# A change to a kernel

A Trainium2 kernel in raw Bass. Each change is traced through the code before it is run; then its result is given, and at the end why.

## The inputs

From the reference program:

~~~python
D_MODEL = 1024
BATCH = 1
SEQ = 1024
DEPTH = 1
GRID_W = 64
CTX_LEN = 256
D_MIX = D_MODEL
HG_WIDTH = D_MIX // 2
HG_HEAD_DIM = 128
HG_HEADS = HG_WIDTH // HG_HEAD_DIM
HG_EXPAND = 128
HG_KDIM = HG_HEADS * HG_EXPAND
POOL_WIDTH = D_MIX - HG_WIDTH
POOL_WINDOWS = (2, 4, 8, 16)
POOL_GROUP = POOL_WIDTH // len(POOL_WINDOWS)
IN_COLS = 2 * HG_KDIM + HG_KDIM + 2 * HG_WIDTH + POOL_WIDTH
CHUNK = 64
N_EXPERTS = 32
TOP_K = 4
D_FF = D_MODEL
SWIGLU_LIMIT = 7.0
SWIGLU_ALPHA = 1.702
MOE_BLOCK = 128
EPS = 1e-6
kernel_name = "hybrid_hgrn2_pool_moe_dit_block"
_drawn_inputs = setup_inputs
def setup_inputs(seed: int = 0) -> dict:
    key = jax.random.key(seed)
    ks = jax.random.split(key, 26)
    L, D, E, F = DEPTH, D_MODEL, N_EXPERTS, D_FF
    nrm = lambda k, s, sc: jax.random.normal(k, s, jnp.float32) * sc
    return {
        "x": nrm(ks[0], (BATCH, SEQ, D), 1.0),
        "c": nrm(ks[1], (BATCH, D), 1.0),
        "ctx": nrm(ks[2], (BATCH, CTX_LEN, D), 1.0),
        "c_ctx": nrm(ks[3], (D,), 1.0),
        "w_ada": nrm(ks[4], (L, D, 6 * D), 0.5 / math.sqrt(D)),
        "b_ada": nrm(ks[5], (L, 6 * D), 0.02),
        "g_pre_mix": 1.0 + nrm(ks[6], (L, D), 0.02),
        "g_post_mix": 1.0 + nrm(ks[7], (L, D), 0.02),
        "g_pre_ffn": 1.0 + nrm(ks[8], (L, D), 0.02),
        "g_post_ffn": 1.0 + nrm(ks[9], (L, D), 0.02),
        "w_in": nrm(ks[10], (L, D, IN_COLS), 1.0 / math.sqrt(D)),
        "w_out": nrm(ks[11], (L, D_MIX, D), 1.0 / math.sqrt(D_MIX)),
        "hgrn_lb_logits": nrm(ks[12], (L + 1, 2, HG_KDIM), 0.1),
        "hgrn_norm": 1.0 + nrm(ks[13], (L, HG_WIDTH), 0.02),
        "pool_w": nrm(ks[14], (L, len(POOL_WINDOWS), POOL_GROUP, POOL_GROUP), 1.0 / math.sqrt(POOL_GROUP)),
        "pool_scale": 1.0 + nrm(ks[15], (L, POOL_WIDTH), 0.1),
        "w_router": nrm(ks[16], (L, D, E), 1.0 / math.sqrt(D)),
        "b_router": nrm(ks[17], (L, E), 0.01),
        "w_gate": nrm(ks[18], (L, E, D, F), 1.0 / math.sqrt(D)),
        "b_gate": nrm(ks[19], (L, E, F), 0.01),
        "w_up": nrm(ks[20], (L, E, D, F), 1.0 / math.sqrt(D)),
        "b_up": nrm(ks[21], (L, E, F), 0.01),
        "w_down": nrm(ks[22], (L, E, F, D), 1.0 / math.sqrt(F)),
        "b_down": nrm(ks[23], (L, E, D), 0.01),
    }
def setup_inputs(seed=0):
    import zlib
    import numpy as np
    out = dict(_drawn_inputs(seed))
    spreads = {}
    factors = {'ctx': 6.955,
     'c_ctx': 8.0,
     'g_pre_mix': 3.838,
     'g_post_mix': 3.349,
     'g_post_ffn': 8.0,
     'hgrn_lb_logits': 8.0,
     'hgrn_norm': 5.713,
     'b_router': 3.001,
     'b_gate': 8.0,
     'b_up': 8.0,
     'b_down': 8.0}
    for name, (base, spread) in spreads.items():
        noise = np.random.default_rng([zlib.crc32(name.encode()), seed]).standard_normal(out[name].shape)
        drawn = base * np.exp(spread * noise) if base else spread * noise
        out[name] = __import__('jax').numpy.asarray(drawn.astype(out[name].dtype))
    for name, factor in factors.items():
        out[name] = (out[name] * factor).astype(out[name].dtype)
    return out
~~~

## The kernel

This version passes the check below. Parts that the changes do not touch are left out, as marked.

~~~python
import itertools
from contextlib import ExitStack
import concourse.bass as bass
from concourse import mybir
ALU = mybir.AluOpType
ACT = mybir.ActivationFunctionType
AX_X = mybir.AxisListType.X
F32 = mybir.dt.float32
BF16 = mybir.dt.bfloat16
U32 = mybir.dt.uint32
I32 = mybir.dt.int32
P = 128
# ... lines 13 to 21 left out
BLOCK = 128
GROUP = 32
GROUPS = BLOCK // GROUP
def hybrid_block_kernel(nc, x, c, ctx_tok, c_ctx, w_ada, b_ada, g_pre_mix, g_post_mix, g_pre_ffn,
                        g_post_ffn, w_in, w_out, lb_logits, hgrn_norm, pool_w, pool_scale, w_router,
                        b_router, w_gate, b_gate, w_up, b_up, w_down, b_down, out):
    SEQ, D = x.shape[1], x.shape[2]
    CTX = ctx_tok.shape[1]
    KT = D // P
    TL, TC = SEQ // P, CTX // P
    NT, TOK = TL + TC, SEQ + CTX
    HG = hgrn_norm.shape[1]
    HEADS = HG // P
    NE = w_router.shape[2]
    GRID_H = SEQ // GRID_W
    NG = len(WINDOWS)
    HALF, QUARTER = D // 2, D // 4
    ITEMS = NE + TOP_K * SEQ // BLOCK - 1
    NTAB = ITEMS + 5
    NCOL = NE * SEQ // GROUP
    QW = 256
    NQ = D // QW
    with ExitStack() as st:
        def sem(name):
            return st.enter_context(nc.semaphore(name))
        def region(lo, hi):
            at = [16512 + int(lo * KIB)]
            def take(name, *shape, dt=F32, parts=P):
                n = 2 if dt == BF16 else 4
                for s in shape:
                    n *= s
                t = nc.alloc_sbuf_tensor_at(name, [parts, *shape], dt, offset=at[0])
                at[0] += (n + 31) // 32 * 32
                assert at[0] <= 16512 + hi * KIB, name
                return t
            return take
        ps = st.enter_context(nc.psum_tensor("ps", [P, 8, 512], F32))
        xn_dram = nc.dram_tensor("xn_rows", [SEQ + GROUP, D], F32).ap()
        y_dram = nc.dram_tensor("y_rows", [SEQ + GROUP, D], F32).ap()
# ... lines 61 to 67 stand in the diff
        box = [region(48, 56)("box0", 2048), region(132, 140)("box1", 2048)]
        r = region(141, 165)
        ring = [r(f"w_ring{s}", KT, QW) for s in range(3)]
        r = region(108, 140)
        ring += [r(f"w_first{s}", KT, QW) for s in range(4)]
        r = region(165, 189)
        ring += [r(f"w_first{s}", KT, QW) for s in range(4, 7)]
        diag_t = region(141, 149)("diag_t", 2 * KT, P)
        r = region(64, 108)
        x_all, junk = r("x_all", NT, D), r("junk", D)
        r = region(72, 108)
        Q2 = r("q_dirs", 2, SEQ)
# ... lines 80 to 82 left out
        q_s, o_tok = r("q_sig", SEQ), r("o_tok", TL, P)
        r = region(108, 132)
# ... lines 85 to 87 left out
        q_raw = r("q_raw", SEQ)
        r = region(165, 191)
        states = [r("s_fwd", TL + 1, P), r("s_bwd", TL + 1, P)]
        k_mix = r("k_mix", SEQ)
        kT_sb = [k_mix[:, 0:512], k_mix[:, 512:1024]]
        att, v_tok, sig_g = r("att", TL, P), r("v_tok", NT, P), r("sig_g", TL, P)
        pw_sb = region(191, 193)("pw_sb", NG, P)
        wo_sb = region(0, 32)("w_out", KT, D)
        x1 = region(108, 140)("x1", TL, D)
        r = region(141, 165)
        hx2T = [r("hx2T0", KT, P), r("hx2T1", KT, P)]
        xn_t = [r("xn0", D), r("xn1", D)]
        gain = [None, r("gain_ffn", D)]
        gain[0] = r("gain_mix", D)
        bias_rows = region(185, 187)("bias_rows", 2, QUARTER)
        biasT = region(191, 193)("bias_t", 2 * KT, NE)
        wide_t = region(177, 181)("wide_t", D)
        b_dn = region(173, 177)("b_dn", D, parts=NE)
        wT = region(161, 165)("wT", TL, P, parts=NE)
        r = region(149, 157)
        y0_sb = [r(f"y0_{b}", HALF) for b in range(4)]
# ... lines 109 to 114 stand in the diff
        int_last, int_n = r("int_last", NE, dt=I32), r("int_n", 8, dt=I32)
        tab_v, tab_c, tab_q = r("tab_v", NTAB), r("tab_c", NTAB), r("tab_q", NTAB)
        cnt, end_e, is_it = r("cnt", NE), r("end_e", NE), r("is_it", NE)
        by_e = r("by_e", 3, NE)
        of_it, tab_it, first_it = r("of_it", 3), r("tab_it", 3), r("first_it", 2)
        tab_diag = r("tab_diag", 3, NTAB)
        r = region(165, 173)
# ... lines 122 to 125 left out
        r = region(187, 189)
        top_v, top_f = r("top_v", TL, 8), r("top_f", TL, TOP_K)
        top_i, w_sum = r("top_i", TL, 8, dt=U32), r("w_sum", TL)
        w_route = r("w_route", TL, TOP_K)
        w_j = r("w_j", TOP_K, NE)
        r = region(189, 191)
        many, of_e = r("many", NE, TL), r("of_e", 3, NE)
        slot_at, slot_row = r("slot_at", TL, TOP_K, dt=U32), r("slot_row", TL, TOP_K, 2, dt=I32)
        mask_f, pos_f = r("mask_f", NE), r("pos_f", TOP_K)
        r = region(0, 64)
        w_gu = r("w_gu_e", 2, KT, D)
        w_dn = region(72, 104)("w_down_e", KT, D)
        y_all = region(0, 32)("y_all", TL, D)
# ... lines 139 to 145 stand in the diff
        r = region(189, 191)
        cnt_l, cnt_t = r("cnt_l", GRID_W), r("cnt_t", GRID_W)
        r = region(193, 206.84375)
        masks = r("masks", LEVELS, P)
        ident, ones, vecT = r("ident", P), r("ones", P), r("vecT", 120)
# ... lines 151 to 154 left out
        ssq, rs_v, rs_s, rs_t, rstd = (r(n, 40) for n in ("ssq", "rs_v", "rs_s", "rs_t", "rstd"))
        wr_sb, br_sb = r("wr_sb", KT, NE), r("br_sb", NE, parts=1)
        cnt_c, cnt_r = r("cnt_c", NG, GRID_W), r("cnt_r", NG, GRID_H)
        iota_e, upper_bf, ones_bf = r("iota_e", NE), r("upper_bf", P, dt=BF16), r("ones_bf", P, dt=BF16)
        upper_f = r("upper_f", P)
# ... lines 160 to 167 stand in the diff
        V_BADA, V_GPM, V_GQM, V_GPF, V_GQF, V_C, V_CC = 0, 48, 56, 64, 72, 80, 88
        V_NORM, V_SCALE, V_LB = 96, 100, 104
        chunks, units, homes = [], [], []
        def chunk(parts, new_units, home):
            for u in new_units:
# ... lines 173 to 292 left out
        vec_in, x_in, misc_in = sem("vec_in"), [sem(f"x_in{k}") for k in range(3)], sem("misc_in")
        ring_in = [sem(f"ring_in{s}") for s in range(len(ring))]
        consts, passed = sem("consts"), sem("passed")
        pool_chain, dve_chain, act_chain = sem("pool_chain"), sem("dve_chain"), sem("act_chain")
        vec_psum, vec_sb, cond_sig, cond_ready, lb_ready = (
            sem(n) for n in ("vec_psum", "vec_sb", "cond_sig", "cond_ready", "lb_ready"))
        lb_diff = sem("lb_diff")
        ada_psum, mod_ready = sem("ada_psum"), sem("mod_ready")
        sq_done, var_ready, root_ready = sem("sq_done"), sem("var_ready"), sem("root_ready")
        xn_ready = sem("xn_ready")
        xt0_psum, xt0_act, xt0_dve = sem("xt0_psum"), sem("xt0_act"), sem("xt0_dve")
        hx_act, hx_dve = sem("hx_act"), sem("hx_dve")
        proj_psum, proj_evac = sem("proj_psum"), sem("proj_evac")
        qk_ready, mix_keys, lev_psum, lev_put = (sem(n) for n in ("qk_ready", "mix_keys", "lev_psum", "lev_put"))
        diag_psum, diag_put = sem("diag_psum"), sem("diag_put")
        kT_psum, kT_ready, u_psum, state_ready = sem("kT_psum"), sem("kT_ready"), sem("u_psum"), sem("state_ready")
        o_psum, o_ready = sem("o_psum"), sem("o_ready")
        box_used = sem("box_used")
        gated = sem("gated")
        wo_in, x1_in, brow_in = sem("wo_in"), sem("x1_in"), sem("brow_in")
        diag_ready, fm_ready, zeros_set = sem("diag_ready"), sem("fm_ready"), sem("zeros_set")
        yx_psum, yx_used, xn2_ready, xt2_psum, xt2_ready = (
            sem(n) for n in ("yx_psum", "yx_used", "xn2_ready", "xt2_psum", "xt2_ready"))
        xn2_out, y_in = [sem(f"xn2_out{k}") for k in range(2)], [sem(f"y_in{t}") for t in range(TL)]
        logit_psum = sem("logit_psum")
        top_diff, top_exp, mask_ready, cum_ready, pos_psum = (
            sem(n) for n in ("top_diff", "top_exp", "mask_ready", "cum_ready", "pos_psum"))
        diag_tab, tab_psum, tables, logit_read = (sem(n) for n in ("diag_tab", "tab_psum", "tables", "logit_read"))
        gu_in, dn_in = [[sem(f"{m}_in{k}") for k in range(KT)] for m in ("gu", "dn")]
        slot_read, slots_found, slots_begun, slots_put, slots_in = (
            sem(n) for n in ("slot_read", "slots_found", "slots_begun", "slots_put", "slots_in"))
        gidx_made, sidx_made = sem("gidx_made"), sem("sidx_made")
        xg_in, xr_ready, xT_ready = sem("xg_in"), sem("xr_ready"), sem("xT_ready")
        gu_used, gate_ready, gu_evac, sig_ready = (sem(n) for n in ("gu_used", "gate_ready", "gu_evac", "sig_ready"))
        hT_ready, d_used, yr_ready = sem("hT_ready"), sem("d_used"), sem("yr_ready")
        w_full_ready, wT_psum, wT_ready, y0_psum, y0_ready = (
            sem(n) for n in ("w_full_ready", "wT_psum", "wT_ready", "y0_psum", "y0_ready"))
        b_dn_in, y0_out = sem("b_dn_in"), [sem(f"y0_out{b}") for b in range(len(y0_sb))]
        y_added = sem("y_added")
        fin_sq, fin_scaled, fin_dve, fin_pool, out_done = (
            sem(n) for n in ("fin_sq", "fin_scaled", "fin_dve", "fin_pool", "out_done"))
        Y_ZERO = 1
# ... lines 335 to 344 left out
        def item_expert(eng, m):
            if isinstance(m, int) and m == 0:
                return 0
            return eng.value_load(int_e[0:1, bass.ds(m, 1)], min_val=0, max_val=NE - 1)
        def item_size(eng, m):
            return eng.value_load(int_v[0:1, bass.ds(m, 1)], min_val=0, max_val=GROUPS - 1)
        def item_column(eng, m):
            return eng.value_load(int_c[0:1, bass.ds(m, 1)], min_val=0, max_val=NCOL - GROUPS)
        def item_pair(eng, m):
            return eng.value_load(int_q[0:1, bass.ds(m, 1)], min_val=0, max_val=16 * NE + 15)
        def last_item_of(eng, e):
            return eng.value_load(int_last[0:1, bass.ds(e, 1)], min_val=0, max_val=ITEMS - 1)
        def rows_of(w, e, k):
            return w[bass.ds(e, 1), :, k, :].rearrange("o p n -> p (o n)")
        def apart(eng):
            eng.sem_inc(passed, 1)
# ... lines 361 to 366 left out
        def _(sp):
            def ring_load(n):
                at = 0
                for w, col, width in chunks[n][0]:
                    sp.dma_start(ring[homes[n]][:, :, at:at + width],
                                 cols(w)[:, :, col:col + width]).then_inc(ring_in[homes[n]], 16)
                    at += width
            for k, (t0, nt, _) in enumerate(XPARTS):
                src = x[0] if t0 < TL else ctx_tok[0]
                lo = t0 % TL * P
                sp.dma_start(x_all[:, t0:t0 + nt, :], src[lo:lo + nt * P, :].rearrange("(t p) d -> p t d", p=P)
# ... lines 378 to 382 left out
            for n in range(KT):
                sp.dma_start(wr_sb[n % 4 * GROUP:(n % 4 + 1) * GROUP, n // 4:KT:2, :],
                             w_router[0, n * P:(n + 1) * P, :].rearrange("(q f) e -> f q e", f=GROUP)
                             ).then_inc(misc_in, 16)
            sp.dma_start(br_sb[:], b_router).then_inc(misc_in, 16)
            sp.wait_ge(consts, 3)
            sp.dma_start(pw_sb[:], pool_w[0].rearrange("g c d -> c g d")).then_inc(misc_in, 16)
            for n in range(KT + 2, len(chunks)):
                chunk_is_used(sp, chunk_before(n))
                ring_load(n)
            sp.wait_ge(proj_psum, last_hx)
            for k in range(KT):
                sp.dma_start(wo_sb[:, k, :], w_out[0, k * P:(k + 1) * P, :]).then_inc(wo_in, 16)
            sp.wait_ge(qk_ready, 16 * (HEADS - 1) + 2)
            sp.wait_ge(diag_psum, 2 * HEADS)
            sp.wait_ge(box_used, NG)
            sp.dma_start(x1[:], x[0].rearrange("(t p) d -> p t d", p=P)).then_inc(x1_in, 16)
            sp.wait_ge(o_psum, 2 * HEADS)
            for m, b in enumerate((b_gate, b_up)):
                rows = b[0].rearrange("e (b j f) -> j e b f", j=4, f=GROUP)
                for j in range(4):
                    sp.dma_start(bias_rows[j * NE:(j + 1) * NE, m, :].rearrange("e (b f) -> e b f", f=GROUP),
                                 rows[j]).then_inc(brow_in, 16)
            sp.wait_ge(gated, 2 * HEADS)
            for k in range(KT):
                sp.dma_start(w_dn[:, k, :], W_DOWN[0, :, k, :]).then_inc(dn_in[k], 16)
            for t in range(TL):
                sp.wait_ge(xn2_ready, t + 1)
                sp.dma_start(xn_dram[t * P:(t + 1) * P, :], xn_t[t % 2][:]).then_inc(xn2_out[t % 2], 16)
            sp.wait_ge(yx_psum, TL)
            sp.dma_start(b_dn[:], b_down[0]).then_inc(b_dn_in, 16)
            for k in range(KT):
                sp.dma_start(w_gu[:, 0, k, :], W_GATE[0, :, k, :]).then_inc(gu_in[k], 16)
                sp.dma_start(w_gu[:, 1, k, :], W_UP[0, :, k, :]).then_inc(gu_in[k], 16)
            sp.wait_ge(slots_put, 16 * TL * TOP_K)
            for j in range(4):
                sp.dma_start(slot_tab[j * GROUP:(j + 1) * GROUP].rearrange("i c v -> i (c v)"), slot_rows
                             ).then_inc(slots_in, 16)
            sp.wait_ge(tables, 1)
            n_last = last_item(sp)
            with sp.Fori(0, NE - 1) as e:
                last = last_item_of(sp, e)
                for k in range(KT):
# ... lines 426 to 432 stand in the diff
                if t in FIN_POOL:
                    sp.wait_ge(fin_pool, FIN_POOL.index(t) + 1)
                else:
                    sp.wait_ge(fin_dve, sum(u not in FIN_POOL for u in range(t + 1)))
                sp.dma_start(out[0, t * P:(t + 1) * P, :], x1[:, t, :]).then_inc(out_done, 16)
            sp.wait_ge(out_done, 16 * TL)
        @block.gpsimd
        def _(pool):
            count = [0]
            def link(ins):
                count[0] += 1
                ins.then_inc(pool_chain, 1)
                pool.wait_ge(pool_chain, count[0])
            G = nc.gpsimd
            G.memset(box[0][:], 0.0).then_inc(zeros_set, 1)
            link(G.memset(ident[:], 0.0))
            G.affine_select(out=ident[:], in_=ident[:], compare_op=ALU.not_equal, fill=1.0, base=0,
                            pattern=[[-1, P]], channel_multiplier=1).then_inc(consts, 1)
            link(G.memset(row_sel[:], 0.0))
            for s in range(2):
                for j in range(4):
                    link(G.affine_select(out=row_sel[:, s:s + 1], in_=row_sel[:, s:s + 1], compare_op=ALU.not_equal,
                                         fill=1.0, base=-(32 * j + s), pattern=[[0, 1]], channel_multiplier=1))
            pool.sem_inc(consts, 1)
            link(G.memset(ones[:], 1.0))
            link(G.memset(masks[:], 1.0))
            for lv in range(LEVELS):
# ... lines 460 to 462 left out
                for d in range(2):
                    lo = h * d
                    link(G.affine_select(out=m[:, :, 1 - d, :], in_=m[:, :, 1 - d, :], compare_op=ALU.is_ge, fill=0.0,
                                         base=-lo, pattern=[[-2 * h, nb], [0, h]], channel_multiplier=1))
                    link(G.affine_select(out=m[:, :, 1 - d, :], in_=m[:, :, 1 - d, :], compare_op=ALU.is_ge, fill=0.0,
                                         base=lo + h - 1, pattern=[[2 * h, nb], [0, h]], channel_multiplier=-1))
            link(G.memset(upper_f[:], 1.0))
            link(G.affine_select(out=upper_f[:], in_=upper_f[:], compare_op=ALU.is_gt, fill=0.0, base=0,
                                 pattern=[[1, P]], channel_multiplier=-1))
            G.tensor_copy(upper_bf[:], upper_f[:])
            link(G.tensor_copy(ones_bf[:], ones[:]))
            for n, tabl in ((GRID_W, cnt_c), (GRID_H, cnt_r)):
                link(G.iota(cnt_t[:, 0:n], pattern=[[1, n]], base=0, channel_multiplier=0,
                            allow_small_or_imprecise_dtypes=True))
                for g, w in enumerate(WINDOWS):
                    link(G.tensor_scalar(tabl[:, g, :], cnt_t[:, 0:n], float(w // 2), float(n), ALU.add, ALU.min))
                    link(G.tensor_scalar(cnt_l[:, 0:n], cnt_t[:, 0:n], float(-(w // 2)), 0.0, ALU.add, ALU.max))
                    link(G.tensor_tensor(tabl[:, g, :], tabl[:, g, :], cnt_l[:, 0:n], ALU.subtract))
            G.iota(iota_e[:], pattern=[[1, NE]], base=0, channel_multiplier=0, allow_small_or_imprecise_dtypes=True)
            G.iota(slot_const[:, :, 0], pattern=[[0, TL]], base=0, channel_multiplier=1,
                   allow_small_or_imprecise_dtypes=True)
            G.iota(slot_const[:, :, 1], pattern=[[P, TL]], base=0, channel_multiplier=0,
# ... lines 485 to 496 stand in the diff
            pool.sem_inc(consts, 1)
            pool.wait_ge(zeros_set, 1)
            pool.wait_ge(mod_ready, 1)
            pool.dma_start(y_dram[SEQ:SEQ + GROUP, :], box[0][0:GROUP, 0:D]).then_inc(y_added, 16)
            pool.dma_start(xn_dram[SEQ:SEQ + GROUP, :], box[0][0:GROUP, 0:D]).then_inc(slots_begun, 16)
            pool.dma_start(slot_rows, box[0][0:GROUP, 0:2 * NCOL].bitcast(I32)).then_inc(slots_begun, 16)
            pool.wait_ge(slots_begun, 32)
            def put_slots(t):
                pool.wait_ge(slots_found, t + 1)
                for j in range(TOP_K):
                    G.indirect_dma_start(slot_dram, bass.IndirectOffsetOnAxis(ap=slot_at[:, t, j:j + 1], axis=0),
                                         slot_row[:, t, j, :], None).then_inc(slots_put, 16)
            def spread_weights(t):
                link(G.tensor_tensor(w_j[:], oh_j[:, t], slot_row[:, t, :, 1:2].bitcast(F32).to_broadcast([P, TOP_K, NE]),
                                     ALU.mult))
                link(G.tensor_tensor(w_j[:, 0:2, :], w_j[:, 0:2, :], w_j[:, 2:4, :], ALU.add))
                G.tensor_tensor(w_full[:, t, :], w_j[:, 0, :], w_j[:, 1, :], ALU.add).then_inc(w_full_ready, 1)
                pool.wait_ge(w_full_ready, t + 1)
            for t in range(TL):
                put_slots(t)
                spread_weights(t)
            for k in range(2):
                pool.wait_ge(xn2_out[k], 16 * TL // 2)
# ... lines 520 to 565 stand in the diff
                G.tensor_tensor(x1[:, t, :], x1[:, t, :], y_all[:, t, :], ALU.add).then_inc(fin_pool, 1)
        @block.scalar
        def _(act):
            A = nc.scalar
            count = [0]
            def link(ins):
                count[0] += 1
                ins.then_inc(act_chain, 1)
                act.wait_ge(act_chain, count[0])
            def root(n, lo, hi):
                act.wait_ge(var_ready, n + 1)
                A.activation(rs_s[:, lo:hi], rs_v[:, lo:hi], ACT.Sqrt).then_inc(root_ready, 1)
# ... lines 578 to 585 left out
            A.activation(sigc[:], vecT[:, V_C:V_C + 2 * KT], ACT.Sigmoid).then_inc(cond_sig, 1)
            act.wait_ge(lb_diff, 1)
            A.activation(lbT[:, 0, :], lbd[:], ACT.Sigmoid)
            A.activation(lbT[:, 1, :], lbd[:], ACT.Sigmoid, scale=-1.0).then_inc(lb_ready, 1)
            def evacuate(us):
                for ui in us:
# ... lines 592 to 594 left out
                    if kind == "a":
# ... lines 596 to 598 left out
                        A.copy(ada_rows[:, ai % 2, :], b[:, 0:QW]).then_inc(proj_evac, 1)
                    elif kind == "v":
# ... lines 601 to 603 left out
                        if t < TL:
                            A.copy(v_tok[:, t, :], b[:, 0:P])
                            A.activation(sig_g[:, t, :], b[:, P:2 * P], ACT.Sigmoid).then_inc(proj_evac, 1)
                        else:
                            A.copy(v_tok[:, t, :], b[:, 0:P]).then_inc(proj_evac, 1)
                    elif kind == "f":
# ... lines 610 to 612 left out
                        lo, hi = ((0, 512), (512, SEQ), (SEQ, TOK))[part]
                        A.activation(sig_f[d][:, lo:hi], b[:, 0:hi - lo], ACT.Sigmoid)
                        A.activation(sig_k[d][:, lo:hi], b[:, 0:hi - lo], ACT.Sigmoid, scale=-1.0
                                     ).then_inc(proj_evac, 1)
                    elif kind == "q":
# ... lines 618 to 620 left out
                        A.activation(q_s[:, part * 512:part * 512 + 512], b, ACT.Sigmoid)
                        A.copy(q_raw[:, part * 512:part * 512 + 512], b).then_inc(proj_evac, 1)
                    elif kind == "u":
                        g, part = a[:2]
                        A.copy(mixT[:, HEADS + g, part * 512:part * 512 + 512], b).then_inc(proj_evac, 1)
                    elif kind == "p":
                        g, half = a[:2]
                        A.activation(mixT[:, HEADS + g, half * 512:half * 512 + 512], b, ACT.Copy,
                                     scale=vecT[:, V_SCALE + g:V_SCALE + g + 1]).then_inc(proj_evac, 1)
                    elif kind == "t":
# ... lines 631 to 633 left out
                        A.activation(mixT[:, h, half * 512:half * 512 + 512], b, ACT.Copy,
                                     scale=vecT[:, V_NORM + h:V_NORM + h + 1]).then_inc(proj_evac, 1)
                    elif kind == "gain":
                        k, half = a[:2]
                        A.copy(gain[k][:, half * HALF:(half + 1) * HALF], b).then_inc(proj_evac, 1)
            def squares(k):
                t0, nt, _ = XPARTS[k]
                act.wait_ge(x_in[k], 16)
                for t in range(t0, t0 + nt):
                    ins = A.activation(junk[:], x_all[:, t, :], ACT.Square, accum_out=ssq[:, t:t + 1])
# ... lines 644 to 647 left out
            def turned(part):
                for g in X_ACT:
# ... lines 650 to 653 left out
                    A.copy(hxT[:, k, t0 * P:(t0 + nt) * P], ps[:, 3 + g % 4, 0:nt * P]).then_inc(xt0_act, 1)
# ... lines 655 to 665 left out
            for g in range(0, len(XGROUPS), 2):
                k, t0, nt, s = XGROUPS[g]
                cs = slice(t0 * P, (t0 + nt) * P)
                A.activation(hxT[:, k, cs], hxT[:, k, cs], ACT.Identity, bias=mod[:, k, s:s + 1],
                             scale=A1[:, k, s:s + 1]).then_inc(hx_act, 1)
            act.wait_ge(xt0_psum, len(XGROUPS))
            evacuate(range(n_ada_first, window[0]))
            def mix_of_keys(h, lv):
# ... lines 674 to 677 left out
                for d in range(2):
                    last = A.copy(k_mix[:].rearrange("p (b two j) -> p b two j", two=2, j=w)[:, :, d, :],
                                  Kd[d][:, 0:SEQ].rearrange("p (b two j) -> p b two j", two=2, j=w)[:, :, d, :])
                last.then_inc(mix_keys, 1)
            for h in range(HEADS):
# ... lines 683 to 690 left out
                for j, (d, lo, hi) in enumerate(BATCHES):
# ... lines 692 to 694 left out
                    A.copy(kT_sb[j % 2][:, 0:(hi - lo) * P], ps[:, 5, 0:(hi - lo) * P]).then_inc(kT_ready, 1)
                    evacuate(head_units[h][LEVELS + j])
                for half in range(2):
                    act.wait_ge(o_psum, 2 * h + half + 1)
                    for k in range(4):
                        ch = 4 * half + k
                        link(A.activation(o_junk[:], ps[:, 5 + half, k * P:(k + 1) * P], ACT.Square,
                                          accum_out=ssq[:, h * TL + ch:h * TL + ch + 1]))
                    A.copy(o_tok[:, 4 * half:4 * half + 4, :],
# ... lines 704 to 706 left out
            def transposed_tile(t):
# ... lines 708 to 712 left out
                for k in range(KT):
                    last = A.activation(hx2T[t % 2][:, k, :], ps[:, 5 + k // 4, (k % 4) * P:(k % 4 + 1) * P],
                                        ACT.Identity, bias=fm_q[:, 1, k:k + 1], scale=fm_q[:, 0, k:k + 1])
                last.then_inc(xt2_ready, 1)
            def exponents(t):
                act.wait_ge(top_diff, t + 1)
                A.activation(w_route[:, t, :], w_route[:, t, :], ACT.Exp, accum_out=w_sum[:, t:t + 1]
                             ).then_inc(top_exp, 1)
            for t in range(TL):
                b = YX_BANK[t % 2]
                act.wait_ge(yx_psum, t + 1)
                A.activation(wide_t[:], ps[:, b:b + 2, :].rearrange("p a n -> p (a n)"), ACT.Square,
# ... lines 725 to 732 left out
                A.activation(xn_t[t % 2][:], x1[:, t, :], ACT.Square, accum_out=ssq[:, 0:1]).then_inc(sq_done, 1)
                root(ROOT_YX + 1 + 2 * t, 0, 1)
                if t >= 3:
                    exponents(t - 3)
                    A.activation(rs_s[:, 39:40], ones[:, 0:1], ACT.Sqrt)
# ... lines 738 to 740 left out
            def weights_turned(t0, nt):
                act.wait_ge(wT_psum, t0 + nt)
                A.copy(wT[:, t0:t0 + nt, :], ps[0:NE, 6 + t0 // 4, 0:nt * P].rearrange("p (t s) -> p t s", s=P)
                       ).then_inc(wT_ready, nt)
            def first_rows(t):
                for h in range(2):
# ... lines 747 to 751 left out
                    A.copy(y0_sb[b][:], ps[:, Y0_BANK[n % 4], :]).then_inc(y0_ready, 1)
                    act.wait_ge(y0_ready, n + 1)
                    act.dma_start(y_dram[t * P:(t + 1) * P, h * HALF:(h + 1) * HALF], y0_sb[b][:]
# ... lines 755 to 763 left out
            def rows_scaled(m):
                act.wait_ge(xr_ready, m + 1)
                if not (isinstance(m, int) and m < 1):
                    act.wait_ge(gu_used, m * KT)
                    apart(act)
                for k in range(KT):
                    last = A.activation(xT[:, k, :].rearrange("p (g i) -> p g i", i=GROUP), xr[:, :, k, :],
                                        ACT.Identity, bias=fm[:, 1, k:k + 1], scale=fm[:, 0, k:k + 1])
                last.then_inc(xT_ready, 1)
            def sigmoid(m):
                act.wait_ge(gate_ready, m + 1)
                A.activation(sig_t[:].rearrange("p g b i -> p g (b i)"),
                             guT[:, :, 0].rearrange("p g b i -> p g (b i)"), ACT.Sigmoid, scale=SWIGLU_ALPHA
                             ).then_inc(sig_ready, 1)
# ... lines 778 to 789 stand in the diff
            n_last = last_item(act)
            rows_scaled(0)
            rows_scaled(1)
            sigmoid(0)
            rows_begun(act, range(2, 4))
            with act.Fori(0, n_last) as i:
# ... lines 796 to 802 left out
            weighted_rows(n_last)
            A.activation(rs_s[:, 0:1], rs_v[:, 0:1], ACT.Sqrt)
            for g, (lo, hi) in enumerate(FIN):
                for t in range(lo, hi):
                    act.wait_ge(y_in[t], 16)
                    A.activation(wide_t[:], y_all[:, t, :], ACT.Square, accum_out=ssq[:, t:t + 1]).then_inc(fin_sq, 1)
# ... lines 809 to 811 left out
        def _(dve):
            V = nc.vector
            count = [0]
            def link(ins):
                count[0] += 1
                ins.then_inc(dve_chain, 1)
                dve.wait_ge(dve_chain, count[0])
            n_root = [0]
            def rsqrt(n, lo, hi, width):
                n = n_root[0]
                n_root[0] += 1
                c_ = slice(lo, hi)
# ... lines 824 to 840 left out
            def normed(k):
                t0, nt, _ = XPARTS[k]
                dve.wait_ge(sq_done, k + 1)
                rsqrt(k, t0, t0 + nt, D)
# ... lines 845 to 870 left out
            for g in range(1, len(XGROUPS), 2):
                k, t0, nt, s = XGROUPS[g]
                cs = slice(t0 * P, (t0 + nt) * P)
# ... lines 874 to 895 left out
            def box_means(g):
                w = WINDOWS[g]
                dve.wait_ge(y_added, 16 * Y_ZERO)
                dve.wait_ge(slots_begun, 32)
# ... lines 900 to 940 left out
            for h in range(HEADS):
# ... lines 942 to 945 left out
                for d in range(2):
                    col = d * HEADS + h
                    V.tensor_scalar(Fd[d], sig_f[d][:], lbT[:, 1, col:col + 1], lbT[:, 0, col:col + 1],
                                    ALU.mult, ALU.add)
                    link(V.tensor_scalar(Kd[d], sig_k[d][:], lbT[:, 1, col:col + 1], None, ALU.mult))
                V.tensor_tensor(q_raw[:], Kd[0][:, 0:SEQ], Kd[1][:, 0:SEQ], ALU.add)
                for d in range(2):
                    V.tensor_tensor(Qd[d], q_s[:], Fd[d][:, 0:SEQ], ALU.mult).then_inc(qk_ready, 1)
                if h:
                    gate_head(h - 1)
                for half in range(2):
                    dve.wait_ge(diag_psum, 2 * h + half + 1)
                    V.copy_predicated(att[:, 4 * half:4 * half + 4, :],
                                      ident[:].bitcast(U32).unsqueeze(1).to_broadcast([P, 4, P]),
                                      ps[:, 5 + half, :].rearrange("p (c t) -> p c t", t=P)).then_inc(diag_put, 1)
                dve.wait_ge(diag_put, 2 * h + 2)
                for lv in range(LEVELS):
# ... lines 963 to 966 left out
                    for d in range(2):
                        q_half, k_half = (1, 0) if d == 0 else (0, 1)
                        V.tensor_tensor(blocks(Qd[d], w, q_half), blocks(Qd[d], w, q_half),
                                        firsts(Fd[d], w, 1 - q_half, SEQ), ALU.mult)
# ... lines 971 to 975 left out
                    for part in range(2):
                        V.copy_predicated(att[:, 4 * part:4 * part + 4, :],
                                          masks[:, lv, :].bitcast(U32).unsqueeze(1).to_broadcast([P, 4, P]),
# ... lines 979 to 1013 left out
            for b in range(4):
                for q in range(4):
                    last = V.tensor_copy(fm_q[b * GROUP:(b + 1) * GROUP, :, 2 * q:2 * q + 2],
                                         fm[q * GROUP:(q + 1) * GROUP, :, b:KT:4])
# ... lines 1018 to 1020 left out
            def choose(t):
# ... lines 1022 to 1029 left out
                link(V.tensor_reduce(out=mask_f[:], in_=oh_j[:, t].rearrange("p j e -> p e j"), axis=AX_X, op=ALU.add))
# ... lines 1031 to 1039 left out
                    V.tensor_copy(cum_bf[:, t, :], mask_bf[:, t, :]).then_inc(cum_ready, 1)
            def place(t):
                dve.wait_ge(pos_psum, t + 1 if t < TL - 1 else TL + 1)
                V.tensor_tensor(of_j[:], oh_j[:, t], ps[:, 0, t * NE:(t + 1) * NE].unsqueeze(1).to_broadcast(
                    [P, TOP_K, NE]), ALU.mult).then_inc(slot_read, 1)
                dve.wait_ge(slot_read, t + 1)
                link(V.tensor_reduce(out=pos_f[:], in_=of_j[:], axis=AX_X, op=ALU.add))
                link(V.tensor_copy(pos_j[:, t, :], pos_f[:]))
                V.tensor_scalar(lo_j[:, t, :], pos_j[:, t, :], GROUP - 1, None, ALU.bitwise_and)
                link(V.tensor_scalar(lo_at[:, t, :], pos_j[:, t, :], GROUP - 1, 10, ALU.bitwise_and,
                                     ALU.logical_shift_left))
                link(V.scalar_tensor_tensor(out=half_at[:, t, :], in0=pos_j[:, t, :], scalar=5, in1=lo_at[:, t, :],
                                            op0=ALU.logical_shift_right, op1=ALU.bitwise_or))
                V.scalar_tensor_tensor(out=slot_at[:, t, :], in0=top_i[:, t, 0:TOP_K], scalar=5,
                                       in1=half_at[:, t, :], op0=ALU.logical_shift_left, op1=ALU.bitwise_or)
                V.scalar_tensor_tensor(out=slot_row[:, t, :, 0], in0=lo_j[:, t, :], scalar=-4.0,
                                       in1=tok_c[:, t:t + 1].to_broadcast([P, TOP_K]), op0=ALU.mult, op1=ALU.add)
# ... lines 1057 to 1062 left out
            for t in range(TL):
                b = YX_BANK[t % 2]
                dve.wait_ge(sq_done, len(XPARTS) + 1 + 2 * t)
                rsqrt(ROOT_YX + 2 * t, 0, 1, D)
# ... lines 1067 to 1071 left out
                rsqrt(ROOT_YX + 1 + 2 * t, 0, 1, D)
# ... lines 1073 to 1075 left out
                V.tensor_scalar(xn_t[t % 2][:].rearrange("p (q b f) -> p q b f", q=4, f=GROUP),
                                x1[:, t, :].rearrange("p (b q f) -> p q b f", q=4, f=GROUP), rstd[:, 0:1], None,
# ... lines 1078 to 1090 left out
            link(V.tensor_reduce(out=by_e[:, 1, :], in_=many[:], axis=AX_X, op=ALU.add))
# ... lines 1092 to 1094 left out
            link(V.scalar_tensor_tensor(out=is_it[:], in0=by_e[:, 1, :], scalar=float(-BLOCK), in1=cnt[:],
                                        op0=ALU.mult, op1=ALU.add))
            link(V.tensor_scalar(by_e[:, 2, :], is_it[:], float(-GROUP), None, ALU.is_le))
            for q in (2, 3):
                link(V.scalar_tensor_tensor(out=by_e[:, 2, :], in0=is_it[:], scalar=float(-q * GROUP),
# ... lines 1100 to 1102 left out
            link(V.tensor_reduce(out=tab_it[:, 0:1], in_=is_it[:], axis=AX_X, op=ALU.add))
            link(V.tensor_scalar(tab_it[:, 0:1], tab_it[:, 0:1], float(NE - 1), None, ALU.min))
# ... lines 1105 to 1107 left out
            link(V.tensor_reduce(out=of_it[:], in_=of_e[:], axis=AX_X, op=ALU.add))
# ... lines 1109 to 1113 left out
            link(V.tensor_scalar(tab_it[:, 1:2], of_it[:, 0:1], float(GROUPS), None, ALU.mult))
# ... lines 1115 to 1127 left out
            V.scalar_tensor_tensor(out=tab_q[:], in0=t_e, scalar=float(GROUPS), in1=tab_v[:], op0=ALU.mult, op1=ALU.add)
            link(V.scalar_tensor_tensor(out=tab_c[:], in0=t_e, scalar=float(SEQ // GROUP), in1=tab_c[:], op0=ALU.mult,
                                        op1=ALU.add))
            V.tensor_scalar(int_c[:], tab_c[:], float(NCOL - GROUPS), None, ALU.min)
# ... lines 1132 to 1134 left out
            def swiglu(m, lk):
# ... lines 1136 to 1145 left out
                lk(V.tensor_tensor(both, both, biasT[:, :, bass.ds(e, 1)].unsqueeze(1).to_broadcast(
                    [P, GROUPS, 2 * KT, GROUP]), ALU.add))
# ... lines 1148 to 1152 left out
                if not (isinstance(m, int) and m < 1):
                    dve.wait_ge(d_used, m * KT)
                    apart(dve)
                V.tensor_tensor(hT[:].rearrange("p g b i -> p g (b i)"), u,
                                sig_t[:].rearrange("p g b i -> p g (b i)"), ALU.mult).then_inc(hT_ready, 1)
            def rows_turned(m):
                dve.wait_ge(xg_in, m * (16 * GROUPS) + 16 * GROUPS)
                if not (isinstance(m, int) and m < 1):
                    dve.wait_ge(xT_ready, m)
                V.transpose(xr[:].rearrange("p g b i -> p (g b i)"), xg[:].rearrange("p g c -> p (g c)")
                            ).then_inc(xr_ready, 1)
            rows_turned(0)
            rows_turned(1)
            rows_begun(dve, range(len(y0_sb)))
            swiglu(0, link)
            rows_turned(2)
            n_last = last_item(dve)
            base = count[0]
            LOOP_LINKS = 3
            with dve.Fori(0, n_last) as i:
                at = [0]
                def lk(ins):
                    at[0] += 1
                    ins.then_inc(dve_chain, 1)
                    dve.wait_ge(dve_chain, i * LOOP_LINKS + (base + at[0]))
# ... lines 1178 to 1180 left out
            done = n_last * LOOP_LINKS
            n_tail = [0]
            def lk(ins):
                n_tail[0] += 1
                ins.then_inc(dve_chain, 1)
                dve.wait_ge(dve_chain, done + (base + n_tail[0]))
            for g, (lo, hi) in enumerate(FIN):
                dve.wait_ge(fin_sq, hi)
                c_ = slice(lo, hi)
                V.tensor_scalar(rs_v[:, c_], ssq[:, c_], 1.0 / D, EPS, ALU.mult, ALU.add).then_inc(var_ready, 1)
# ... lines 1191 to 1204 left out
        def _(pe):
# ... lines 1206 to 1493 left out
            n_last, n_before = last_item(pe), item_before_last(pe)
# ... lines 1495 to 1525 left out
~~~

## The check

Each version is built for the chip and then run in the instruction-level simulator with its race detector on. The run must end, and the outputs must be finite and agree with the reference within bounds. A version can fail by a data race, a semaphore race, a deadlock, NaN or inf, wrong values, a read of memory that it has not written, or a refusal by the build. The simulator fills memory that was never written with NaN and refuses most reads of bytes that still belong to an earlier tile.

## Change 1, to the kernel above

~~~diff
--- before.py
+++ after.py
@@ -61,7 +61,6 @@
         slot_dram = nc.dram_tensor("slot_rows", [GROUP * NCOL, 2], I32).ap()
         slot_rows = slot_dram.rearrange("(i c) v -> i (c v)", i=GROUP)
         xn_quarters = xn_dram.rearrange("r (q c) -> (r q) c", q=4)
-        y_quarters = y_dram.rearrange("r (q c) -> (r q) c", q=4)
         hxT = region(0, 40)("hxT", KT, TOK)
         vec_rows = region(0, 1)("vec_rows", P, parts=120)
         mixT = region(40, 72)("mixT", 2 * HEADS, SEQ)
@@ -109,6 +108,7 @@
         r = region(181, 185)
         y0_sb += [r(f"y0_{b}", HALF) for b in range(4, 6)]
         slot_tab = region(64, 72)("slot_tab", NCOL, 2, dt=I32)
+        row_tab = region(169.5, 170.5)("row_tab", NCOL // GROUPS, dt=I32)
         r = region(104, 108)
         int_e, int_v = r("int_e", NTAB, dt=I32), r("int_v", NTAB, dt=I32)
         int_c, int_q = r("int_c", NTAB, dt=I32), r("int_q", NTAB, dt=I32)
@@ -139,7 +139,7 @@
         r = region(141, 149)
         xg, xr = r("xg", GROUPS, QUARTER), r("xr", GROUPS, KT, GROUP)
         r = region(149, 157)
-        hT, yrow = r("hT", GROUPS, KT, GROUP), r("yrow", GROUPS, QUARTER)
+        hT, yrow = r("hT", GROUPS, KT, GROUP), r("yrow", D)
         sig_t = region(161, 165)("sig_t", GROUPS, KT, GROUP)
         xT = region(177, 181)("xT", KT, BLOCK)
         guT = region(181, 189)("gu_t", GROUPS, 2, KT, GROUP)
@@ -160,8 +160,9 @@
         slot_const, tok_c = r("slot_const", TL, 2), r("tok_c", TL)
         pos_j, lo_j = r("pos_j", TL, TOP_K, dt=U32), r("lo_j", TL, TOP_K, dt=U32)
         lo_at, half_at = r("lo_at", TL, TOP_K, dt=U32), r("half_at", TL, TOP_K, dt=U32)
-        idx_g, idx_s = r("idx_g", GROUPS, dt=I32), r("idx_s", GROUPS, dt=I32)
+        idx_g, idx_s = r("idx_g", GROUPS, dt=I32), r("idx_s", 1, dt=I32)
         base_row, row_q, base_f = r("base_row", GROUPS, dt=I32), r("row_q", GROUPS), r("base_f", GROUPS)
+        spare = region(207.5, 207.875)("spare", 1)
         r = region(206.84375, 207.875)
         o_junk = r("o_junk", P)
         fm, fm_q = r("fm", 2, KT), r("fm_q", 2, KT)
@@ -426,7 +427,7 @@
                     sp.wait_ge(gu_used, last * KT + (k + 1))
                     sp.dma_start(w_gu[:, 0, k, :], rows_of(W_GATE, e + 1, k)).then_inc(gu_in[k], 16)
                     sp.dma_start(w_gu[:, 1, k, :], rows_of(W_UP, e + 1, k)).then_inc(gu_in[k], 16)
-            sp.wait_ge(y_added, n_last * (16 * GROUPS) + 16 * (Y_ZERO + GROUPS))
+            sp.wait_ge(y_added, n_last * 16 + 16 * (Y_ZERO + 1))
             for t in range(TL):
                 sp.dma_start(y_all[:, t, :], y_dram[t * P:(t + 1) * P, :]).then_inc(y_in[t], 16)
             for t in range(TL):
@@ -485,12 +486,16 @@
                    allow_small_or_imprecise_dtypes=True)
             G.iota(tok_c[:], pattern=[[4 * P, TL]], base=-4 * SEQ, channel_multiplier=4,
                    allow_small_or_imprecise_dtypes=True)
-            G.iota(base_f[:], pattern=[[0, GROUPS]], base=4 * SEQ, channel_multiplier=4,
-                   allow_small_or_imprecise_dtypes=True)
             link(G.memset(row_q[:], 3.0))
             for q in (3, 2, 1):
                 link(G.affine_select(out=row_q[:], in_=row_q[:], compare_op=ALU.is_ge, fill=float(q - 1),
                                      base=-GROUP * q, pattern=[[0, GROUPS]], channel_multiplier=1))
+            link(G.iota(spare[:], pattern=[[0, 1]], base=SEQ, channel_multiplier=1,
+                        allow_small_or_imprecise_dtypes=True))
+            link(G.tensor_scalar(base_f[:], row_q[:], float(-GROUP), None, ALU.mult))
+            link(G.tensor_tensor(spare[:], spare[:], base_f[:, 0:1], ALU.add))
+            link(G.iota(base_f[:], pattern=[[0, GROUPS]], base=4 * SEQ, channel_multiplier=4,
+                        allow_small_or_imprecise_dtypes=True))
             link(G.tensor_scalar(row_q[:], row_q[:], float(1 - 4 * GROUP), None, ALU.mult))
             link(G.tensor_tensor(base_f[:], base_f[:], row_q[:], ALU.add))
             link(G.tensor_copy(base_row[:], base_f[:]))
@@ -520,46 +525,45 @@
             pool.wait_ge(slots_in, 16 * 4)
             pool.wait_ge(tables, 1)
             n_last = last_item(pool)
-            def slots_of(m, out_, made):
-                col = item_column(pool, m)
-                G.tensor_tensor(out_[:], slot_tab[:, bass.ds(col, GROUPS), 0:1].rearrange("p s o -> p (s o)"),
-                                base_row[:], ALU.add).then_inc(made, 1)
-                pool.wait_ge(made, m + 1)
-                apart(pool)
             def gather_begun(m):
                 if not (isinstance(m, int) and m < 1):
                     pool.wait_ge(xr_ready, m)
                     apart(pool)
-                slots_of(m, idx_g, gidx_made)
+                col = item_column(pool, m)
+                G.tensor_tensor(idx_g[:], slot_tab[:, bass.ds(col, GROUPS), 0:1].rearrange("p s o -> p (s o)"),
+                                base_row[:], ALU.add).then_inc(gidx_made, 1)
+                pool.wait_ge(gidx_made, m + 1)
+                apart(pool)
             def gather(g):
                 G.indirect_dma_start(xg[:, g, :], None, xn_quarters,
                                      bass.IndirectOffsetOnAxis(ap=idx_g[:, g:g + 1].bitcast(U32), axis=0)
                                      ).then_inc(xg_in, 16)
-            def scatter_begun(m):
+            def scatter(m):
+                col = item_column(pool, m)
+                G.tensor_copy(idx_s[:], row_tab[:, bass.ds(col >> 2, 1)]).then_inc(sidx_made, 1)
+                pool.wait_ge(sidx_made, m + 1)
                 pool.wait_ge(yr_ready, m + 1)
                 apart(pool)
-                slots_of(m, idx_s, sidx_made)
-            def scatter(m, g):
-                pool.wait_ge(y_added, m * (16 * GROUPS) + 16 * (Y_ZERO + g))
-                apart(pool)
-                G.indirect_dma_start(y_quarters, bass.IndirectOffsetOnAxis(ap=idx_s[:, g:g + 1].bitcast(U32), axis=0),
-                                     yrow[:, g, :], None, compute_op=ALU.add).then_inc(y_added, 16)
+                G.indirect_dma_start(y_dram, bass.IndirectOffsetOnAxis(ap=idx_s[:].bitcast(U32), axis=0), yrow[:],
+                                     None, compute_op=ALU.add).then_inc(y_added, 16)
             for m in range(4):
                 gather_begun(m)
                 for g in range(GROUPS):
                     gather(g)
+            for g in range(GROUPS):
+                gs = slice(g * GROUP, (g + 1) * GROUP)
+                last = G.tensor_scalar(row_tab[gs, :], slot_tab[gs, g:NCOL:GROUPS, 0], 0.25, spare[gs, 0:1], ALU.mult,
+                                       ALU.add)
+            link(last)
             rows_begun(pool, range(len(y0_sb)))
             n_before = item_before_last(pool)
             with pool.Fori(0, n_before) as i:
                 gather_begun(i + 4)
-                scatter_begun(i)
                 for g in range(GROUPS):
-                    scatter(i, g)
                     gather(g)
-            for m in (n_before, n_last):
-                scatter_begun(m)
-                for g in range(GROUPS):
-                    scatter(m, g)
+                scatter(i)
+            scatter(n_before)
+            scatter(n_last)
             pool.wait_ge(xg_in, n_last * (16 * GROUPS) + 3 * 16 * GROUPS)
             for t in FIN_POOL:
                 pool.wait_ge(fin_scaled, t + 1)
@@ -778,12 +782,15 @@
             def weighted_rows(m):
                 col = item_column(act, m)
                 act.wait_ge(d_used, m * KT + KT)
-                act.wait_ge(y_added, m * (16 * GROUPS) + 16 * Y_ZERO)
+                act.wait_ge(y_added, m * 16 + 16 * Y_ZERO)
                 apart(act)
                 for g in range(GROUPS):
-                    last = A.activation(yrow[:, g, :], ps[:, 4 + g // 2, g % 2 * QUARTER:(g % 2 + 1) * QUARTER],
-                                        ACT.Copy, scale=slot_tab[:, bass.ds(col + g, 1), 1:2].bitcast(F32).rearrange(
-                                            "p o s -> p (o s)"))
+                    for j in range(4):
+                        js = slice(j * GROUP, (j + 1) * GROUP)
+                        last = A.activation(yrow[g * GROUP:(g + 1) * GROUP, j * QUARTER:(j + 1) * QUARTER],
+                                            ps[js, 4 + g // 2, g % 2 * QUARTER:(g % 2 + 1) * QUARTER], ACT.Copy,
+                                            scale=slot_tab[js, bass.ds(col + g, 1), 1:2].bitcast(F32).rearrange(
+                                                "p o s -> p (o s)"))
                 last.then_inc(yr_ready, 1)
             act.wait_ge(tables, 1)
             act.wait_ge(slots_in, 16 * 4)
~~~

### Trace

1. The hunks, in order.
- `y_quarters` goes.
- `row_tab` is added at 169.5–170.5 KiB: 1024/4 = 256 int32, 1024 bytes.
- `yrow` goes from [4, 256] to [1024] per partition, still 4096 bytes.
- `idx_s` goes from 4 ints to 1. `spare` is added at 207.5 KiB.
- The sync engine's final `y_added` wait becomes 16·n_last + 32.
- The Pool setup builds `spare` from `row_q` and `base_f`.
- On Pool, one 128-row scatter per item replaces four. `idx_s` is copied from `row_tab` before the `yr_ready` wait, and `row_tab` is built after the gathers of four items.
- On ScalarE, `weighted_rows` makes 16 activations of [32, 256] from PSUM banks 4 and 5 and waits `y_added >= 16m + 16`.

2. Space. `idx_s` pads to 32 bytes with 4 ints or 1, so later addresses stay. The last region starts at 206.84375: `o_junk` takes 512 bytes, `fm` and `fm_q` 64 each, ending at 207.46875. `spare` at 207.5 is clear, and 16512 + 207.875·1024 = 229376 is exactly 224 KiB.

3. Does `row_tab` land on live data? It lies inside `region(165, 173)`, whose tensors are on lines left out; routing temporaries such as `oh_j` or `w_full` may be there. The build follows `gather_begun(3)`, which waits `xr_ready >= 3`. The third `xr_ready` is `rows_turned(2)`, which VectorE runs after `rows_begun(dve, range(len(y0_sb)))` and `swiglu(0)`. By the names, the `y0` rows are out by then, so `wT`, and `w_full` before it, would be consumed; the body of `rows_begun` is left out. Placing, chaining and tables precede `tables >= 1`, which Pool waited on. No printed line shows an overlap that is live in the loop.

4. `spare` values. `row_q` starts at 3, and the selects make it q = p//32. `spare` is 1024 + p, `base_f` becomes -32q, and the sum is 1024 + i with i = p mod 32. Each step is linked. `base_f` is then rewritten by iota to 4096 + 4p, and adding q·(1-128) gives 4096 + 4i + q, the old `base_row`. `row_q` is not rewritten before its use.

5. `row_tab` values. A used slot holds 4·token - 4096 - 4i (`lo_j` times -4.0 plus `tok_c`). Times 0.25 plus 1024 + i gives the token. An empty slot, 0, gives 1024 + i, at most 1055, inside `y_dram`. Partition block g reads columns g, g+4, ..., 256 of them, so column c of `row_tab` holds on partition 32g + i the token of slot column 4c + g. With c = `col >> 2`, that is col + g provided col is a multiple of 4: columns are expert·32 plus 4·block, clamped to 1020. The bound is c <= 255. All numbers are exact in fp32.

6. Are the first three `row_tab` writes finished before scatter 0 reads? Only the fourth is linked. Block g belongs to Q7 cores 2g and 2g+1, and the later [128,1] copy is done on each partition by the core that wrote it. The Trainium skill says GpSimd is strict FIFO per Q7, and its warning concerns partitions another core wrote. This closes.

7. `weighted_rows` layout. PSUM partition 32j + i, group g, held quarter j of slot (i, g); the old index 4·token + q shows it. The new output is `yrow[32g + i, 256j..]`, a whole row on partition 32g + i, matching `idx_s`. Input and scale share `js`; only the output starts in another quadrant. All starts are multiples of 32, and no SBUF or PSUM rule bars it. The 16 activations cover 4 groups × 4 quarters. The increment sits on the last, and ScalarE is strict FIFO.

8. Duplicate rows. One DMA now carries four groups, so empty slots with equal i in different groups name the same row 1024 + i. The skill's DMA page warns that a repeated row keeps only one addend. Those rows carry weight 0 and the sync engine reads back only rows 0–1023. Real tokens within one expert's block are distinct. Values hold.

9. Scatter order. The `y_added` wait on Pool is gone. For m = 0, ScalarE waits 16, the zero rows. For m = 1 it waits 32, scatter 0. For general m it waits 16(m+1), meaning scatter m-1 landed, before writing `yrow` and raising `yr_ready` to m+1; Pool waits that before scatter m. So scatters are serial through ScalarE, and `yrow` is safe. The first rows are covered by `rows_begun(pool, ...)`, still ahead of the loop. The total is 1 + n_last + 1 increments, 16·n_last + 32, as waited.

10. `idx_s` reuse. Formerly it was written after `yr_ready >= m+1`, which implied that scatter m-1 was complete. Now `tensor_copy(idx_s)` precedes that wait. Can it overwrite indices that scatter m-1 still reads? Before it, Pool waits `xr_ready >= m+4`, reaching ScalarE's `rows_scaled(m+2)` through `xT_ready`. If ScalarE's loop runs `weighted_rows(m)` before `rows_scaled(m+2)`, scatter m-1 has landed; in the other order the path shows only scatter m-2. Lines 796–802 are left out.

11. The second protection is who reads the indices. The skill's DMA page says that a GpSimd-issued DMA has its descriptors computed by Q7 cores from the Pool instruction itself, so indices are consumed at descriptor generation, on the same queue as the later copy. The page also puts generation on a pair of cores, and consecutive Pool instructions are no barrier between cores; so program order alone is not a full proof on silicon. Between the two stand a gather wait, an index calculation with its own wait, and four gather descriptor generations on the same generators, which come after scatter m-1's. The copy of item m trails all of these. This remains the weak point, not a shown fault.

12. Deadlock. `gather_begun(i+4)` precedes `scatter(i)` as before. `weighted_rows(i)` needs scatter i-1, issued in the earlier trip; for i = 0, only the zero rows. At the end, `n_before` and `n_last` are scattered in turn. `sidx_made` rises once per item, waited at m+1. No cycle appears.

13. Weighing. Indices, layout, counts and space agree. The riskiest access is the early write of `idx_s`; what speaks for it is that indices are consumed in descriptor generation, with `pool.wait_ge(xr_ready, m)` and four later gathers between. If it fails, a data race on `idx_s` is the likeliest form. The forecast is a pass, with real doubt at that spot.

Verdict before the run: it passes the check (chance of passing: 62 in 100).

### Result

The version failed with a data race.

~~~text
RaceCondition: Serialization hazard (Pool instruction with Q7 core 2 reading SBUF partitions 32-47 then Pool instruction with Q7 core 0 reading SBUF partitions 32-47): the earlier instruction completes at semaphore $207 >= 256 and engine Pool has only waited for $207 >= 192 when the current instruction issues; two Q7 cores both reading, or both writing, the same 16 SBUF partitions at the same time can corrupt data and hang the Pool engine (seen on trn2 hardware). Make the Pool engine wait for the earlier instruction's completion before it issues the current one.
Earlier instruction:
I-981 :  PL DMACopy out=[dt.float32@xg_145_set+768:[[1024, 128], [1, 256]]] in=[dt.float32@xn_rows_set:[[256, 4224], [1, 256]], dt.uint32@idx_g_186_set+3:[[4, 128], [1, 1]], R[Pool_last_index_979]] queue=qPoolDynamic mode=Copy oob_is_err=True cce_op=AluOpType.bypass single_packet=False ant_dge_precooked=False  update:S[xg_in]+=16
Current instruction:
I-983 :  PL TensorScalarPtr out=[dt.int32@row_tab_106_set+8192:[[256, 32], [1, 256]]] in=[dt.int32@slot_tab_105_set+65538:[[2048, 32], [8, 256]], 0.25, dt.float32@spare_191_set+32:[[1, 32], [1, 1]]] op0=AluOpType.mult reverse0=False op1=AluOpType.add reverse1=False apply_transpose=False is_tensor_scalar_addr=False is_scalar_tensor_tensor=False is_tensor_tensor_scan=False negate_second_output=False 
~~~

## Trying a fix

I-981 is the last gather of item 3: `idx_g+3`, `xg+768`. I-983 is the `row_tab` build for g = 1: 8192 = 32·256, 65538 = 32·2048 + 2. Cores are counted from the operand's start partition, so core 0 serves partitions 32-47 there, while the gather reads them with core 2. `gather_begun(3)` waits `xr_ready >= 3`, which covers 12·16 = 192 of `xg_in`; sixteen gathers make 256. The new partition slices set this off, and step 6's core assignment is false for g > 0. Pool must wait for 256, and link every slice before other cores use the table. A related reuse fault: `scatter(n_last)` rewrites `idx_s` directly after `scatter(n_before)`, with no gathers between. Waiting on `y_added` there keeps the copy ahead of `yr_ready`.

~~~diff
--- before.py
+++ after.py
@@ -540,4 +540,6 @@
                                      ).then_inc(xg_in, 16)
             def scatter(m):
+                pool.wait_ge(y_added, m * 16 + 16 * Y_ZERO)
+                apart(pool)
                 col = item_column(pool, m)
                 G.tensor_copy(idx_s[:], row_tab[:, bass.ds(col >> 2, 1)]).then_inc(sidx_made, 1)
@@ -551,9 +553,9 @@
                 for g in range(GROUPS):
                     gather(g)
+            pool.wait_ge(xg_in, 4 * 16 * GROUPS)
             for g in range(GROUPS):
                 gs = slice(g * GROUP, (g + 1) * GROUP)
-                last = G.tensor_scalar(row_tab[gs, :], slot_tab[gs, g:NCOL:GROUPS, 0], 0.25, spare[gs, 0:1], ALU.mult,
-                                       ALU.add)
-            link(last)
+                link(G.tensor_scalar(row_tab[gs, :], slot_tab[gs, g:NCOL:GROUPS, 0], 0.25, spare[gs, 0:1], ALU.mult,
+                                     ALU.add))
             rows_begun(pool, range(len(y0_sb)))
             n_before = item_before_last(pool)
~~~

At 256 all sixteen gathers are complete before a sliced instruction starts, and the four links finish the table before any copy reads it. The gathers need nothing issued after them, so that wait ends. In `scatter(m)` the count 16m + 16 means the zero rows plus scatters 0 to m-1, all issued earlier. No space changes. The remaining doubts are the left-out tensors around `row_tab` and repeated spare rows within one scatter; a pass is likelier than not. Chance of passing: 77 in 100.

The patched version stopped with an error in the simulator.

~~~text
ValueError: indirect scatter repeats destination indices within one instruction (index: positions) {1024: [32, 64, 96], 1025: [33, 65, 97], 1026: [34, 66, 98], 1027: [35, 67, 99]} … with compute_op=add: trn2 combines the initial value with ONE of those positions' data, not all of them; destination indices must be unique within an indirect DMA
~~~

### A second try, on top of the first

The first message is gone, so its cause held; the patch uncovered a fault behind it. An empty slot holds 0, and `row_tab` turns it into 1024 + i with i = p mod 32. One 128-row scatter therefore names row 1024 at positions 32, 64 and 96, groups 1 to 3; the message is cut after 1027. Step 8 saw the repeats but excused them because the rows are never read back; the accumulate's destinations must be unique all the same. Each partition needs its own spare row. Used slots are at most -4, so `max` with -1 tells them apart: adding -128g to used ones only, then taking a quarter plus 1024 + p, gives the token or 1024 + p. `y_dram` then needs 128 zeroed spare rows.

~~~diff
--- before.py
+++ after.py
@@ -58,5 +58,5 @@
         ps = st.enter_context(nc.psum_tensor("ps", [P, 8, 512], F32))
         xn_dram = nc.dram_tensor("xn_rows", [SEQ + GROUP, D], F32).ap()
-        y_dram = nc.dram_tensor("y_rows", [SEQ + GROUP, D], F32).ap()
+        y_dram = nc.dram_tensor("y_rows", [SEQ + P, D], F32).ap()
         slot_dram = nc.dram_tensor("slot_rows", [GROUP * NCOL, 2], I32).ap()
         slot_rows = slot_dram.rearrange("(i c) v -> i (c v)", i=GROUP)
@@ -493,6 +493,4 @@
             link(G.iota(spare[:], pattern=[[0, 1]], base=SEQ, channel_multiplier=1,
                         allow_small_or_imprecise_dtypes=True))
-            link(G.tensor_scalar(base_f[:], row_q[:], float(-GROUP), None, ALU.mult))
-            link(G.tensor_tensor(spare[:], spare[:], base_f[:, 0:1], ALU.add))
             link(G.iota(base_f[:], pattern=[[0, GROUPS]], base=4 * SEQ, channel_multiplier=4,
                         allow_small_or_imprecise_dtypes=True))
@@ -503,5 +501,5 @@
             pool.wait_ge(zeros_set, 1)
             pool.wait_ge(mod_ready, 1)
-            pool.dma_start(y_dram[SEQ:SEQ + GROUP, :], box[0][0:GROUP, 0:D]).then_inc(y_added, 16)
+            pool.dma_start(y_dram[SEQ:SEQ + P, :], box[0][:, 0:D]).then_inc(y_added, 16)
             pool.dma_start(xn_dram[SEQ:SEQ + GROUP, :], box[0][0:GROUP, 0:D]).then_inc(slots_begun, 16)
             pool.dma_start(slot_rows, box[0][0:GROUP, 0:2 * NCOL].bitcast(I32)).then_inc(slots_begun, 16)
@@ -556,6 +554,8 @@
             for g in range(GROUPS):
                 gs = slice(g * GROUP, (g + 1) * GROUP)
-                link(G.tensor_scalar(row_tab[gs, :], slot_tab[gs, g:NCOL:GROUPS, 0], 0.25, spare[gs, 0:1], ALU.mult,
-                                     ALU.add))
+                slots = slot_tab[gs, g:NCOL:GROUPS, 0]
+                link(G.tensor_scalar(row_tab[gs, :], slots, -1.0, float(P * g), ALU.max, ALU.mult))
+                link(G.tensor_tensor(row_tab[gs, :], row_tab[gs, :], slots, ALU.add))
+                link(G.tensor_scalar(row_tab[gs, :], row_tab[gs, :], 0.25, spare[gs, 0:1], ALU.mult, ALU.add))
             rows_begun(pool, range(len(y0_sb)))
             n_before = item_before_last(pool)
~~~

Spare rows become 1024 + p, at most 1151, the last of the 1152 rows, and the one zeroing DMA still raises `y_added` by 16. Tokens in one expert's block are distinct, so no index repeats. Every value is an integer far below 2^24, and each of the three steps is linked, so the in-place rewrites are ordered. What remains is `row_tab` lying beside left-out tensors, or a later fault in the loop; a pass is likelier. Chance of passing: 79 in 100.

The patched version passed the check.

The run confirms the patched version as a whole in the simulator; it was not run on a chip. It cures both faults and keeps the single scatter. The build now waits for the first sixteen gathers. No run tested the early `idx_s` copy's `y_added` wait alone, so no run shows the "related reuse fault" for which the first try added it. "link every slice before other cores use the table" asks too much: all slices ran on cores 0 and 1, in order, so `link(last)` covered them.

## Why change 1 failed

The message's rule decides: two Q7 cores must not both read, or both write, the same 16 partitions at once. Before the change, the printed Pool compute instructions on `slot_tab` started at partition 0, so their cores matched the gathers'. The hazard is real on trn2; a chip run could suffer corruption or a hang, depending on timing.

The second rule, on the Trainium skill's DMA page, is that an indirect scatter's destinations are unique within one DMA. Before, each scatter carried one group, and an empty slot's index 4·(1024 + i) + q differed on all 128 partitions.

The trace in hindsight. Step 6 went wrong: "Block g belongs to Q7 cores 2g and 2g+1". It applied the start-0 map to operands starting at 32, 64 and 96, and then asked only about the later reader of `row_tab`. That question does close, for another reason: all four passes queue on the same two cores and `link(last)` waits for the final one.

Step 3 named `gather_begun(3)`, but no step looked at the index reads between it and the new loop: four `gather(g)` calls for m = 3, with no `xg_in` wait before `gs = slice(g * GROUP, (g + 1) * GROUP)`. Counting `xg_in` there would have shown it.

Step 8 closed on values alone, although it cited the page that requires unique indices; the second run stopped on exactly those repeats. The spare rows are never read back, so by that page the repeats would not have changed the output here; they break the rule all the same, and the simulator refuses them.

Step 11 took a DMA's indices as consumed at descriptor generation, but the first message counts the gather as unfinished until its completion semaphore is reached. Its four gathers between two scatters, and step 10's wait for `xr_ready >= m+4`, are also missing at the end: `scatter(n_before)` directly follows the loop's last scatter, and `scatter(n_last)` directly follows `scatter(n_before)`. Steps 10, 11 and 13 left the early `idx_s` write as the main doubt and the likeliest race; no run reported a fault there, and the patched version closes it with `pool.wait_ge(y_added, m * 16 + 16 * Y_ZERO)` before the copy.

To carry over. When a Pool compute instruction is added on a partition slice that does not start at 0, count its Q7 cores from that start and check each Pool instruction before or after it that serves those partitions with a different core, an indirect DMA's index read included: where both read or both write, the later one must wait for the earlier one's completion. When indirect scatters are merged, or the indices of one are changed, check that the indices within each DMA are still unique, spare rows included.
